# A change to a kernel

A Trainium2 kernel in Tile. Each change is traced through the code before it is run; then its result is given, and at the end why.

## The inputs

From the reference program:

~~~python
D_MODEL = 1024
BATCH = 1
SEQ = 1024
DEPTH = 1
DEC_BATCH = 1
DEC_SEQ = 1024
PAST_LEN = 128
F_WIDTH = D_MODEL
F_GROUPS = 4
F_GROUP_DIM = F_WIDTH // F_GROUPS
H_WIDTH = D_MODEL
H_ORDER = 2
N_DIR = 2
SHORT_CONV = 3
FILT_EMB = 33
FILT_BANDS = (FILT_EMB - 1) // 2
FILT_HIDDEN = 64
N_BRANCH = 2
RMS_EPS = 1e-6
DECAY_TARGET = 1e-2
FAST_DECAY_PCT = 0.3
SLOW_DECAY_PCT = 1.5
PROJ_COLS = 2 * F_WIDTH + (H_ORDER + 1) * H_WIDTH + H_WIDTH + N_BRANCH * D_MODEL
kernel_name = "fourier_hyena_gated_encoder"
_drawn_inputs = setup_inputs
def setup_inputs(seed: int = 0) -> dict:
    key = jax.random.key(seed)
    ks = jax.random.split(key, 20)
    f32 = jnp.float32
    nrm = lambda k, shape, s: jax.random.normal(k, shape, f32) * s
    base_decay = jnp.abs(jnp.linspace(math.log(DECAY_TARGET) / FAST_DECAY_PCT,
                                      math.log(DECAY_TARGET) / SLOW_DECAY_PCT,
                                      H_WIDTH, dtype=f32))
    decay = jnp.broadcast_to(base_decay, (DEPTH, N_DIR, H_ORDER, H_WIDTH))
    decay = decay + nrm(ks[11], (DEPTH, N_DIR, H_ORDER, H_WIDTH), 0.1)
    return {
        "x_prompt": nrm(ks[0], (BATCH, SEQ, D_MODEL), 1.0),
        "x_sample": nrm(ks[1], (DEC_BATCH, DEC_SEQ, D_MODEL), 1.0),
        "g_pre": 1.0 + nrm(ks[2], (DEPTH, D_MODEL), 0.02),
        "w_in": nrm(ks[3], (DEPTH, D_MODEL, PROJ_COLS), D_MODEL ** -0.5),
        "w_short": nrm(ks[4], (DEPTH, SHORT_CONV, 3 * H_WIDTH), SHORT_CONV ** -0.5),
        "filt_w1": nrm(ks[5], (DEPTH, FILT_EMB, FILT_HIDDEN), FILT_EMB ** -0.5),
        "filt_b1": nrm(ks[6], (DEPTH, FILT_HIDDEN), 0.1),
        "filt_freq1": 1.0 + nrm(ks[7], (DEPTH, FILT_HIDDEN), 0.05),
        "filt_w2": nrm(ks[8], (DEPTH, FILT_HIDDEN, FILT_HIDDEN), FILT_HIDDEN ** -0.5),
        "filt_b2": nrm(ks[9], (DEPTH, FILT_HIDDEN), 0.1),
        "filt_freq2": 1.0 + nrm(ks[10], (DEPTH, FILT_HIDDEN), 0.05),
        "filt_w3": nrm(ks[12], (DEPTH, FILT_HIDDEN, N_DIR * H_ORDER * H_WIDTH),
                       FILT_HIDDEN ** -0.5),
        "filt_decay": decay,
        "hyena_d": nrm(ks[13], (DEPTH, H_ORDER, H_WIDTH), 0.1),
        "w_fourier_out": nrm(ks[14], (DEPTH, F_WIDTH, D_MODEL), F_WIDTH ** -0.5),
        "w_hyena_out": nrm(ks[15], (DEPTH, H_WIDTH, D_MODEL), H_WIDTH ** -0.5),
        "b_merge": nrm(ks[16], (DEPTH, N_BRANCH * D_MODEL), 0.01),
        "w_out": nrm(ks[17], (DEPTH, D_MODEL, D_MODEL), D_MODEL ** -0.5),
        "g_post": 1.0 + nrm(ks[18], (DEPTH, D_MODEL), 0.02),
    }
def setup_inputs(seed=0):
    import zlib
    import numpy as np
    out = dict(_drawn_inputs(seed))
    spreads = {}
    factors = {'w_short': 4.295,
     'filt_w1': 6.69,
     'filt_b1': 8.0,
     'filt_freq1': 8.0,
     'filt_w2': 6.327,
     'filt_b2': 8.0,
     'filt_freq2': 8.0,
     'filt_w3': 6.168,
     'filt_decay': 8.0,
     'hyena_d': 3.872,
     'w_hyena_out': 4.272,
     'b_merge': 8.0,
     'g_post': 12.266,
     'w_fourier_out': 3.627}
    for name, (base, spread) in spreads.items():
        noise = np.random.default_rng([zlib.crc32(name.encode()), seed]).standard_normal(out[name].shape)
        drawn = base * np.exp(spread * noise) if base else spread * noise
        out[name] = __import__('jax').numpy.asarray(drawn.astype(out[name].dtype))
    for name, factor in factors.items():
        out[name] = (out[name] * factor).astype(out[name].dtype)
    return out
~~~

## The kernel

This version passes the check below. Parts that the changes do not touch are left out, as marked.

~~~python
import math
from contextlib import ExitStack
import numpy as np
import concourse.bass as bass
import concourse.tile as tile
from concourse import mybir
F32 = mybir.dt.float32
F32R = mybir.dt.float32r
I32 = mybir.dt.int32
AF = mybir.ActivationFunctionType
ALU = mybir.AluOpType
MUL, ADD, SUB = ALU.mult, ALU.add, ALU.subtract
P = 128
D = 1024
L = 1024
NB = 2
C8 = math.sqrt(0.5)
RMS_EPS = 1e-6
BANDS = 16
def _round12(x):
    u = np.ascontiguousarray(x, np.float32).view(np.uint32).astype(np.uint64)
    lsb = (u >> 12) & 1
    u = (u + 0x7FF + lsb) & 0xFFFFF000
    return u.astype(np.uint32).view(np.float32)
def _hl(x):
    h = _round12(x)
    l = _round12(x - h.astype(np.float64))
    return np.ascontiguousarray(np.stack([h, l], axis=1))
PAIRS = [(0, 0), (4, 0), (1, 0), (1, 1), (2, 0), (2, 1), (3, 0), (3, 1)]
# ... lines 30 to 113 left out
NH = 6
NF = 8
IOFF = {}
# ... lines 117 to 120 left out
INVW = _o
GROUPS = [(0, (0, 1)), (2, (4, 5)), (1, (2, 3)), (3, (6, 7))]
KOFF = {0: 0, 1: 8, 2: 16, 3: 24}
class Rooms:
    FIRST = ("q", "w3", "t1", "dec", "db", "x", "yl", "yh")
    def __init__(self, first, rest):
        self.first, self.rest = first, rest
    def tile(self, shape, dtype, tag, name, bufs):
        return (self.first if tag in self.FIRST else self.rest).tile(shape, dtype, tag=tag, name=name, bufs=bufs)
class K:
    def __init__(self, tc, a, dbg=None):
        self.tc, self.nc, self.a = tc, tc.nc, a
        self.dbg = dbg or {}
    def split(self, h, l, src, eng="pool", heng="act"):
        nc = self.nc
        if heng == "act":
            self.rounded = nc.scalar.copy(h, src)
        else:
            nc.vector.tensor_copy(h, src)
        self.left = self.sub(eng, l, src, h)
    def stt(self, eng, out, a, s, b, op0=MUL, op1=ADD):
        return self.nc.vector.scalar_tensor_tensor(out, a, s, b, op0=op0, op1=op1)
    def tt(self, eng, out, a, b, op):
        e = self.nc.gpsimd if eng == "pool" else self.nc.vector
        return e.tensor_tensor(out, a, b, op=op)
    def add(self, eng, out, a, b):
        self.tt(eng, out, a, b, ADD)
    def sub(self, eng, out, a, b):
        return self.tt(eng, out, a, b, SUB)
    def mul(self, eng, out, a, b):
        self.tt(eng, out, a, b, MUL)
    def mm(self, out, lhsT, rhs, start, stop, shared=False):
        return self.nc.tensor.matmul(out, lhsT, rhs, start=start, stop=stop, skip_group_check=shared)
    def setup(self, ctx):
        tc, nc, a = self.tc, self.nc, self.a
        self.cp = cp = ctx.enter_context(tc.tile_pool(name="cp", bufs=1))
        self.ps = ctx.enter_context(tc.tile_pool(name="ps", bufs=2, space=bass.MemoryType.PSUM))
        self.dr = ctx.enter_context(tc.tile_pool(name="dr", bufs=1, space=bass.MemoryType.DRAM))
        def ld(name, shape, src, eng=nc.sync):
            t = cp.tile(shape, F32, name=name)
            eng.dma_start(t, src)
            return t
        self.ident = ld("ident", [P, P], a["c_id"], nc.gpsimd)
        self.gpre = ld("gpre", [P, 8], a["g_pre"], nc.gpsimd)
        self.vec = cp.tile([P, 14], F32, name="vec")
        self.th = cp.tile([P, 48], F32, name="th")
        self.wsh = cp.tile([P, 72], F32, name="wsh")
        self.bm = cp.tile([P, 16], F32, name="bm")
        self.invn = cp.tile([P, 16], F32, name="invn")
        self.ones = cp.tile([P, 2], F32, name="ones")
        nc.gpsimd.memset(self.ones, 1.0)
        dr = self.dr
        def dt(name, shape, dtype=F32):
            return dr.tile(shape, dtype, name=name)
# ... lines 175 to 184 left out
    def open_mm(self, ctx, name):
        self.pm = ctx.enter_context(self.tc.tile_pool(name=name, bufs=2, space=bass.MemoryType.PSUM, reuse_waits="tile"))
    def psum(self, tag, bufs, name, n=512):
        return (self.pm if tag == "mm" else self.ps).tile([P, n], F32, tag=tag, name=name, bufs=bufs)
    def rstd(self, pool, out, ss, n):
        nc = self.nc
        m = pool.tile([P, n], F32, tag=f"rm{n}", name="rs_m", bufs=2)
        t = pool.tile([P, n], F32, tag=f"rt{n}", name="rs_t", bufs=2)
# ... lines 193 to 219 left out
    def hidden(self, layer, px, pf):
        nc, a = self.nc, self.a
        h = px.tile([P, 512], F32, tag="eo", name=f"hd_{layer}", bufs=2)
        z = px.tile([P, L], F32, tag="x", name="hd_z", bufs=3)[:, 0:512]
        if layer == 0:
            w = pf.tile([P, P], F32, tag="sst", name="hd_w", bufs=1)[0:66]
            self.hfb = px.tile([P, 4], F32, name="hd_fb", bufs=1)
# ... lines 227 to 230 left out
            y, k = [pf.tile([P, 512], F32, tag=f"{t}p0", name=f"s{t}", bufs=1 + (t == "p")) for t in "qp"]
        else:
            nc.sync.dma_start(z, self.d_h1)
            w = px.tile([P, P], F32, tag="xg", name="hd_w", bufs=2)
            nc.sync.dma_start(w, a["filt_w2"])
            t = px.tile([P, L], F32, tag="x", name="syk", bufs=3)
# ... lines 237 to 241 left out
    def norm(self, b, px, pf):
        tc, nc, a = self.tc, self.nc, self.a
        ss = px.tile([P, 8], F32, tag="ss", name=f"ss{b}")
        self.rs = rs = px.tile([P, 8], F32, tag="rs", name=f"rs{b}")
        self.diag = dg = px.tile([P, 8, P], F32, tag="dg", name=f"dg{b}", bufs=1)
        for m in range(8):
            x = px.tile([P, D], F32, tag="x", name=f"x{b}_{m}", bufs=3)
            with tc.issue_after(self.stored.ins):
                nc.sync.dma_start(x, a[f"x{b}"][m * P:(m + 1) * P, :])
            sq = px.tile([P, D], F32, tag="xg", name="sq", bufs=2)
# ... lines 252 to 257 left out
    ROWS = ((0, 7, 1, 6), (2, 5, 3, 4))
    def load_rows(self, h, px, pf):
        for m, t in zip(self.ROWS[h], (("ee0", "ee1", "oo0", "oo1"), ("fA", "fB", None, None))[h]):
            if t:
                x = pf.tile([P, D], F32, tag=t, name=f"x0_{m}", bufs=1)
            else:
                x = px.tile([P, D], F32, tag="x", name=f"x0_{m}", bufs=3)
            self.nc.sync.dma_start(x, self.a["x0"][m * P:(m + 1) * P, :])
            self.xs[m] = x
    def scale_rows(self, h, px, ss, rs):
        nc = self.nc
        q = slice(4 * h, 4 * h + 4)
        for j, m in enumerate(self.ROWS[h]):
            sq = px.tile([P, D], F32, tag="xg", name="sq", bufs=2)
# ... lines 272 to 279 left out
    def two_tiles(self, h, kp, px, fo):
        nc = self.nc
        ks = slice(2 * kp, 2 * kp + 2)
        xg = px.tile([P, 2, 514], F32, tag="xg", name=f"xg0_{h}{kp}", bufs=2)
# ... lines 284 to 298 left out
        eo = px.tile([P, 2, 2, 2, P], F32, tag="eo", name="eo", bufs=2)
# ... lines 300 to 306 left out
    def two_weights(self, px, pw, pf, W, kp):
        nc = self.nc
        we = px.tile([P, 2, 260], F32, tag="dg", name="wes", bufs=1)
        wo = pf.tile([P, 2, 256], F32, tag=f"qp{1 - kp % 2}", name="wos", bufs=1)
        g = lambda t: t.rearrange("p (a b) -> p a b", a=2)
        for j in range(2):
            k = 2 * kp + j
            w = pw.tile([P, 2, 2, 130], F32, tag="wfv", name="wfv", bufs=2)
# ... lines 315 to 317 left out
        for i, r in enumerate((we, wo)):
            self.split(*[p[:, 2 * kp:2 * kp + 2] for p in W[i]], r, "pool" if kp and i else "dve", "act")
    def first_half(self, pw, W, fo, px, pf, later):
        tc = self.tc
        self.xs = {}
        ss = px.tile([P, 8], F32, tag="ss", name="ss0")
        self.rs = rs = px.tile([P, 8], F32, tag="rs", name="rs0")
# ... lines 325 to 351 left out
    def xtile(self, b, k, px, fo):
        nc, a = self.nc, self.a
        xt = px.tile([P, 8, P], F32, tag="x", name=f"xk{b}_{k}", bufs=3)
        nc.sync.dma_start(xt, a[f"x{b}"].rearrange("(m p) c -> p m c", p=P)[:, :, k * P:(k + 1) * P])
        xg = px.tile([P, L + 2], F32, tag="xg", name=f"xg{b}_{k}", bufs=2)
# ... lines 357 to 364 left out
        eo = px.tile([P, 2, 2, 256], F32, tag="eo", name="eo", bufs=2)
        fw = xg[:, 0:512].rearrange("p (a r) -> p r a", r=2)
        bw = xg[:, 1024:512:-1].rearrange("p (a r) -> p r a", r=2)
        self.add("dve", eo[:, 0], fw, bw)
        self.sub("pool", eo[:, 1], fw, bw)
        self.split(fo["eh"][:, k], fo["el"][:, k], eo, "dve", "act")
        x5 = fo["x5"][:, k]
        self.split(x5[:, b:b + 33:32], x5[:, 2 + b:35 + b:32], xg[:, 512:513].to_broadcast([P, 2]), "dve", "dve")
    def open_weights(self, pw):
        return [[pw.tile([P, 8, n], F32R, tag=f"{t}{i}", name=f"{t}{i}", bufs=1) for i in range(2)]
                for t, n in (("we", 260), ("wo", 256))]
    def weights(self, pw, W, half, k):
        nc, a = self.nc, self.a
        w = pw.tile([P, 2, 2, 130], F32, tag="wfv", name="wfv", bufs=2)
        nc.sync.dma_start(w.rearrange("p a b c -> p (a b c)"), a["w_fv"][k * P:(k + 1) * P, half])
        we = pw.tile([P, 2, 130], F32, tag="wer", name="wer", bufs=2)
        wo = pw.tile([P, 2, 128], F32, tag="wor", name="wor", bufs=2)
        self.add("dve", we, w[:, :, 0], w[:, :, 1])
        self.sub("pool", wo, w[:, :, 0, 0:128], w[:, :, 1, 0:128])
        for r, t in ((we, W[0]), (wo, W[1])):
            self.split(t[0][:, k], t[1][:, k], r.rearrange("p a b -> p (a b)"), "pool" if r is wo else "dve", "act")
    def mm3(self, out, L_, R_, start, stop):
        self.mm(out, L_[0], R_[0], start, False)
        self.mm(out, L_[0], R_[1], False, False)
        return self.mm(out, L_[1], R_[0], False, stop)
    def pfv(self, p, e, m, k, W, fo):
        r, c0 = m // 2, P * (m % 2)
        self.mm3(p[:, :(260, 256)[e]], (fo["eh"][:, k, e, r, c0:c0 + P], fo["el"][:, k, e, r, c0:c0 + P]),
                 (W[e][0][:, k], W[e][1][:, k]), k == 0, k == 7)
    def operands(self, pf):
        return [[pf.tile([P, 4, n], F32R, tag=f"{t}{i}", name=f"{t}{i}", bufs=1) for i in range(2)]
                for t, n in (("ee", 260), ("oo", 256))]
    def keep(self, made, e, m, p):
        h, l = made[e]
        self.split(h[:, m], l[:, m], p[:, :(260, 256)[e]], "dve", "act")
    def fourier_half(self, b, half, W, fo, px, pf, made=None, begun={}):
        nc = self.nc
        WE, WO = W
        def pair(shape, tag, bufs=1):
            return [pf.tile(shape, F32R, tag=f"{tag}{i}", name=f"{tag}{i}", bufs=bufs) for i in range(2)]
        kept = (0, 2) if made else ()
        made = made or self.operands(pf)
        EE, OO = made
# ... lines 408 to 425 left out
        EX = fo["ex"]
# ... lines 427 to 433 left out
        def stage(np_, data, e, edge, out, tag):
# ... lines 435 to 441 left out
            ev = pf.tile([P, 258], F32, tag="sev", name="sev", bufs=1)[0:np_]
            st = pf.tile([P, 514], F32, tag="sst", name="sst", bufs=1)[0:np_]
# ... lines 444 to 457 left out
        PP = []
# ... lines 459 to 463 left out
        for g in range(2):
# ... lines 465 to 467 left out
            A = pf.tile([P, 1026], F32, tag="fA", name="fA", bufs=1)
            B = pf.tile([P, 1026], F32, tag="fB", name="fB", bufs=1)
            gg = 2 * half + g
            for n in range(2):
# ... lines 472 to 482 left out
                Ps = pf.tile([P, 258], F32, tag="fPs", name="fPs", bufs=2)
                Pm = pf.tile([P, 258], F32, tag="fPm", name="fPm", bufs=1)
# ... lines 485 to 499 left out
    def phase_fourier(self):
        tc, nc, a = self.tc, self.nc, self.a
        with ExitStack() as es:
            self.open_mm(es, "psf")
            px = es.enter_context(tc.tile_pool(name="px", bufs=1, reuse_waits="tile"))
            pw = es.enter_context(tc.tile_pool(name="fw", bufs=1, reuse_waits="tile"))
            pe = es.enter_context(tc.tile_pool(name="fe", bufs=1, reuse_waits="tile"))
            pc = es.enter_context(tc.tile_pool(name="fc", bufs=1, reuse_waits="tile"))
            pf = es.enter_context(tc.tile_pool(name="ff", bufs=1, reuse_waits="tile"))
            fo = {}
            fo["x5"] = pc.tile([P, 8, 36], F32R, name="x5")
            for t in ("r5", "r6"):
                fo[t] = pc.tile([P, 8], F32, name=t)
            fo["x5t"] = pc.tile([P, 260], F32R, name="x5t")
            fo["xx"] = pc.tile([P, 34], F32R, name="xx")
            fo["px"] = pc.tile([P, 514], F32R, name="px")
            fo["ex"] = [pc.tile([P, 4, 34], F32R, name=f"ex{i}") for i in range(2)]
            fo["seq"] = pc.tile([P, 2, 8 * 258], F32R, name="seq")
            fo["alt"] = pc.tile([P, 2 * 86], F32R, name="alt")
            fo["chan"] = pc.tile([P, 2, 3 * P], F32R, name="chan")
            fo["chx"] = pc.tile([P, 2, 2, P], F32R, name="chx")
# ... lines 521 to 531 left out
            for b in range(NB):
                fo["eh"] = pe.tile([P, 8, 2, 2, 256], F32R, tag="eh", name="eh")
                fo["el"] = pe.tile([P, 8, 2, 2, 256], F32R, tag="el", name="el")
                made, begun = None, {}
                if b == 0:
                    self.hidden(0, px, pf)
                    W = self.open_weights(pw)
# ... lines 539 to 544 left out
                for half in ((0, 1), (1, 0))[b]:
                    if b + half not in (0, 2):
                        W = self.open_weights(pw)
# ... lines 548 to 554 left out
    def butterfly(self, ws, xp, xm):
        nc = self.nc
        s = ws.tile([P, 2, 2, P], F32, tag="ez", name="bs", bufs=1)
        b02, b13 = [ws.tile([P, 8, P], F32, tag="b", name=n, bufs=2) for n in ("b02", "b13")]
        b0, b2, b1, b3 = b02[:, 0:4], b02[:, 4:8], b13[:, 0:4], b13[:, 4:8]
        out = {0: b0}
        def split(g, b):
            h = ws.tile([P, 4, P], F32R, tag="bh", name="bh", bufs=2)
            l = ws.tile([P, 4, P], F32R, tag="bl", name="bl", bufs=2)
            self.split(h, l, b, "dve", "act")
            out[g] = (h, l)
# ... lines 566 to 574 left out
        else:
            z = ws.tile([P, 2, 2, P], F32, tag="y", name="bs2", bufs=1)
# ... lines 577 to 594 left out
    def forward(self, g, pairs, B, name):
        X = self.psum("X", 2, name).rearrange("p (h r c) -> p h r c", h=2, r=2)
# ... lines 597 to 604 left out
        def tab(pr, k):
            o = (2 * (pr - 2) + k) * P
            return cf[:, 0, o:o + P], cf[:, 1, o:o + P]
# ... lines 608 to 611 left out
    def filter_rates(self, n, ct, ws, behind=None):
        nc, a = self.nc, self.a
        w3 = ws.tile([P, 256], F32, tag="w3", name="w3", bufs=1)
        nc.sync.dma_start(w3[0:64], a["filt_w3"][n, ct])
        nc.sync.dma_start(w3[64:128], a["filt_w3"][n, ct])
        dec = ws.tile([P, 256], F32, tag="dec", name="dec", bufs=1)
        nc.sync.dma_start(dec, a["filt_decay"][n, ct].partition_broadcast(P))
        with self.tc.issue_after(behind.ins) if behind else ExitStack():
            nc.scalar.activation(dec, dec, AF.Abs)
        return w3, dec
    def filter_taps(self, n, ct, rates, ws):
        nc, a = self.nc, self.a
        w3, dec = rates
        w3s = ws.tile([P, 4, 256], F32R, tag="t1", name="w3s", bufs=1)
        w3h, w3l = w3s[:, 0], w3s[:, 1]
        self.split(w3h, w3l, w3, "dve", "act")
        T = [ws.tile([P, 2, 2, 2, P], F32, tag="x", name=f"T{i}", bufs=4) for i in range(2)]
        acc = ws.tile([P, 2, 2, P], F32, tag="yl", name="acc", bufs=2)
        accf = acc.rearrange("p a d c -> p (a d c)")
        for m in range(4):
            ps = self.psum("T", 2, "pft")
            ex = ws.tile([P, 512], F32, tag="yh", name="ex", bufs=2)
# ... lines 634 to 644 left out
        db = ws.tile([P, P], F32, tag="db", name="db", bufs=1)
# ... lines 646 to 657 left out
    def filter_spectrum(self, n, ct, T, ws):
        nc = self.nc
        E = ws.tile([P, 4, 2, P], F32, tag="t4", name="fE", bufs=2)
        O = ws.tile([P, 4, 2, P], F32, tag="t4", name="fO", bufs=2)
# ... lines 662 to 664 left out
        xp = ws.tile([P, 2, 4, P], F32, tag="q", name="xp", bufs=2)
        xm = ws.tile([P, 2, 4, P], F32, tag="u", name="xm", bufs=1)
# ... lines 667 to 670 left out
        B = self.butterfly(ws, xp, xm)
        for g, pairs in GROUPS:
            X = self.forward(g, pairs, B[g], "pXf")
            kt = ws.tile([P, 8, P], F32, tag="k", name="kt", bufs=2)
            tmp = ws.tile([P, 2, 2, P], F32, tag="tt", name="ktmp", bufs=4)
# ... lines 676 to 682 left out
            else:
                for i, pr in enumerate(pairs):
                    R, I = X[:, i, 0], X[:, i, 1]
# ... lines 686 to 690 left out
                    if i == 0:
                        t2 = ws.tile([P, P], F32, tag="y", name="kt2", bufs=1)
                        nc.scalar.activation(t2, R, AF.Copy, scale=th(4))
                        self.stt("dve", kt[:, 1], I, th(5), t2)
                    else:
                        nc.scalar.mul(kt[:, 3], kt[:, 2], -1.0)
            o = KOFF[g] * P
            dk = self.d_k[n][ct][:, o:o + 8 * P].rearrange("p (a b) -> p a b", a=8)
            nc.sync.dma_start(dk[:, 0:4], kt[:, 0:4])
            for r in range(2):
                nc.sync.dma_start(dk[:, 4 + r::2], kt[:, 4:6])
    def open_x(self, ctx):
        self.wp = ctx.enter_context(self.tc.tile_pool(name="wp", bufs=1, reuse_waits="tile"))
        self.xp = ctx.enter_context(self.tc.tile_pool(name="xp", bufs=1, reuse_waits="tile"))
    def load_x(self, b, ks=range(8)):
        nc = self.nc
        if 0 in ks:
            self.xh, self.xl = [], []
        for k in ks:
            h = self.xp.tile([P, L], F32R, tag=f"xh{k}", name=f"xh{b}_{k}", bufs=1)
            l = self.xp.tile([P, L], F32R, tag=f"xl{k}", name=f"xl{b}_{k}", bufs=1)
            r = l.bitcast(F32)
            nc.sync.dma_start(r, self.d_x[b][k])
            self.split(h, l, r, "dve", "act")
            self.xh.append(h)
            self.xl.append(l)
    def inproj(self, sec, mt, b=None):
        nc, a = self.nc, self.a
        ps = self.psum("mm", 2, "pin", L)
        for q in range(2):
            s = slice(512 * q, 512 * q + 512)
            h = self.wp.tile([P, 4, P], F32R, tag="wh", name="wh", bufs=2)
            l = self.wp.tile([P, 4, P], F32R, tag="wl", name="wl", bufs=2)
            parts = [t.rearrange("p a b -> p (a b)") for t in (h, l)]
            kept = self.d_w[sec - 1][mt] if b is not None else None
            if b:
                for t, k in zip(parts, kept):
                    nc.sync.dma_start(t.bitcast(F32), k[:, s])
            else:
                r = self.wp.tile([P, 512], F32, tag="w", name="wr", bufs=2)
                nc.sync.dma_start(r, a["w_in"][sec, mt][:, s])
                self.split(*parts, r, "pool", "act")
                if kept:
                    for t, k in zip(parts, kept):
                        nc.gpsimd.dma_start(k[:, s], t.bitcast(F32))
            for n in range(2):
                for kk in range(4):
                    k = 4 * q + kk
                    s = slice(512 * n, 512 * n + 512)
                    self.mm3(ps[:, s], (h[:, kk], l[:, kk]), (self.xh[k][:, s], self.xl[k][:, s]), k == 0, k == 7)
        return ps
    def conv(self, sec, ct, ws, name, b):
        nc = self.nc
        ps = self.inproj(sec, ct, b)
        out = ws.tile([P, L], F32, tag="u" if sec == 1 else "x", name=name, bufs=1 if sec == 1 else 4)
        w = lambda j: self.wsh[:, ((sec - 1) * 8 + ct) * 3 + j:((sec - 1) * 8 + ct) * 3 + j + 1]
        nc.scalar.activation(out, ps, AF.Copy, scale=w(1))
        self.stt("dve", out[:, 1:L], ps[:, 0:L - 1], w(0), out[:, 1:L])
        self.stt("dve", out[:, 0:L - 1], ps[:, 1:L], w(2), out[:, 0:L - 1])
        return out
    def spill_gate(self, b, sec, ct, ws):
        nc = self.nc
        ps = self.inproj(sec, ct)
        for n in range(2):
            s = slice(512 * n, 512 * n + 512)
            t = self.wp.tile([P, 512], F32, tag="gt", name="gt", bufs=3)
            if sec:
                nc.scalar.copy(t, ps[:, s])
            else:
                f = self.wp.tile([P, 512], F32, tag="gt", name="fz", bufs=3)
# ... lines 761 to 764 left out
    def conv_front(self, u, ws):
        nc = self.nc
        u4 = u.rearrange("p (n s) -> p n s", n=4)
        eo = ws.tile([P, 2, 4, P], F32, tag="t4", name="eo4", bufs=2)
        self.add("dve", eo[:, 0], u4[:, :, P:2 * P], u4[:, :, P - 1::-1])
        self.sub("dve", eo[:, 1], u4[:, :, P:2 * P], u4[:, :, P - 1::-1])
        xt = ws.tile([P, 2, 4, P], F32, tag="t4", name="xt", bufs=2)
# ... lines 772 to 777 left out
    def conv_back(self, n, ct, B, ws):
        nc = self.nc
        ci = self.cinv
        T = {}
        for g, pairs in GROUPS:
            X = self.forward(g, pairs, B[g], "pX")
            kt = ws.tile([P, 8, P], F32, tag="k", name="k", bufs=2)
            o = KOFF[g] * P
            nc.sync.dma_start(kt.rearrange("p a b -> p (a b)"), self.d_k[n][ct][:, o:o + 8 * P])
            t = ws.tile([P, 2, 2, 2, P], F32, tag="t1", name="t", bufs=1)
# ... lines 788 to 790 left out
            Y = ws.tile([P, 2, 2, P], F32, tag="y" if g else "yl", name="y" if g else "y0", bufs=1 if g else 2)
            self.add("dve", Y, t[:, 0], t[:, 1, :, ::-1])
            if g == 0:
# ... lines 794 to 798 left out
                T[0] = ws.tile([P, 512], F32, tag="tt", name="T0s", bufs=4)
# ... lines 800 to 804 left out
            yh = ws.tile([P, 2, 2, P], F32R, tag="yh", name="yh", bufs=2)
            yl = ws.tile([P, 2, 2, P], F32R, tag="yl", name="yl", bufs=2)
# ... lines 807 to 809 left out
            for r in range(2):
                for i, pr in enumerate(pairs):
                    w = (yh[:, i, r], yl[:, i, r])
                    o = IOFF[pr]
                    if r == 0:
                        out = T4[:, 0::3]
                        R = [ci[:, hl, o + P:o + 3 * P].rearrange("p (a b) -> p a b", a=2) for hl in range(2)]
                    else:
                        out = T4[:, 1:3]
                        R = [ci[:, hl, o:o + 2 * P].rearrange("p (a b) -> p a b", a=2) for hl in range(2)]
                    self.ended = self.mm3(out, w, R, i == 0, i == 1)
            def tt(name):
                return ws.tile([P, 512], F32, tag="tt", name=name, bufs=4)
# ... lines 823 to 825 left out
            elif g == 3:
                S_, D_ = tt("S"), T[1]
                self.add("dve", S_, T[1], Tp)
                self.sub("dve", D_, T[1], Tp)
                ez = ws.tile([P, 2, 256], F32, tag="ez", name="ez", bufs=1)
                self.sub("dve", ez[:, 0], D_[:, 0:256], S_[:, 256:512])
                self.add("dve", ez[:, 1], D_[:, 0:256], S_[:, 256:512])
            else:
                U, V = tt("U"), T[0]
                self.add("dve", U, T[0], Tp)
                self.sub("dve", V, T[0], Tp)
        q = ws.tile([P, 4, 2, P], F32, tag="q", name="q", bufs=2)
# ... lines 838 to 842 left out
        y = ws.tile([P, 4, 256], F32, tag="q", name="yc", bufs=2)
# ... lines 844 to 846 left out
    def gate(self, n, ct, y, g):
        c = n * 8 + ct
        self.stt("dve", g, y, self.invn[:, c:c + 1], g, MUL, MUL)
        return g
    def phase_main(self, nct=8, nb=NB, nf=16):
        tc, nc, a = self.tc, self.nc, self.a
        with ExitStack() as es:
            pool = lambda n: es.enter_context(tc.tile_pool(name=n, bufs=1, reuse_waits="tile"))
            self.open_mm(es, "psm")
            mf, wa, wb, mi = pool("mf"), pool("wa"), pool("wb"), pool("mi")
            ws = Rooms(wa, wb)
            self.load_x(0, range(4))
            self.hid = ws.tile([P, L], F32R, tag="q", name="hid", bufs=2)
            hid = ws.tile([P, L], F32, tag="q", name="hidr", bufs=2)
# ... lines 861 to 868 left out
            self.cfw0 = mf.tile([P, 4 * P], F32, name="cfw0")
            self.cfwd = mf.tile([P, 2, 12 * P], F32R, name="cfwd")
# ... lines 871 to 878 left out
            for i in range(nf):
# ... lines 880 to 886 left out
                if i == 2:
                    self.cinv = mi.tile([P, 2, INVW], F32R, name="cinv")
                    self.cin0 = mi.tile([P, 4 * P], F32, name="cin0")
                    nc.sync.dma_start(self.cin0, a["c_in0"])
                if i in (2, 4, 6):
                    s = slice((2, 4, 6).index(i) * INVW // 3, ((2, 4, 6).index(i) + 1) * INVW // 3)
                    nc.gpsimd.dma_start(self.cinv[:, :, s], a["c_inv"][:, :, s])
            self.branches(nb, nct, ws)
    def branches(self, nb, nct, ws):
        tc, nc = self.tc, self.nc
        steps = []
        for b in range(nb):
            steps.append((b, 0, 0))
            for c in range(1, nct):
# ... lines 901 to 903 left out
        Z, X, G = {}, {}, {}
        def front(i):
            b, n, c = steps[i]
            src = self.conv(1, c, ws, "v", b) if n == 0 else Z.pop(c)
            return self.conv_front(src, ws)
        def gates(i):
            b, n, c = steps[i]
            x = self.conv(2 + n, c, ws, f"x{n + 1}", b)
            if n and b == 0:
                early = c < NH
                ps = None if early else self.inproj(4, c)
                sg = [self.wp.tile([P, 512], F32, tag="gt", name="sg", bufs=3) for q in range(2)]
# ... lines 916 to 923 left out
        def close(i):
            if i in G:
                sg, early = G.pop(i)
                for q in range(2):
                    s = slice(512 * q, 512 * q + 512)
                    if early:
                        with tc.issue_after(self.rounded.ins):
                            nc.scalar.activation(sg[q], sg[q], AF.Silu)
                    self.mul("pool", X[i][:, s], X[i][:, s], sg[q])
        B = front(0)
        gates(0)
        for i, (b, n, c) in enumerate(steps):
# ... lines 936 to 943 left out
            B = nxt
# ... lines 945 to 956 left out
    def times(self, p, A, B, first):
        for k in range(4):
            h, l = A[0][:, k], A[1][:, k]
            for j, (w, x) in enumerate(((h, B[k][0]), (h, B[k][1]), (l, B[k][0]))):
                m = self.mm(p, w, x, first and k + j == 0, k + j == 5, True)
                if k + j == 0:
                    self.tc.keep_in_program_order(m)
    def sums(self, s, r):
        self.sub("dve", s[:, 0::2], r[:, 0:2], r[:, 1::2])
        self.stt("dve", s[:, 1], s[:, 0], -1.0, r[:, 3], MUL, SUB)
        self.add("dve", s[:, 3], s[:, 1], r[:, 2])
    PLAIN = [(5, 0), (5, 1), (6, 0), (6, 1), (5, 2), (5, 3), (6, 2), (6, 3), (5, 4), (5, 5), (6, 4), (6, 5)]
    def phase_gates(self):
        tc, nc, a = self.tc, self.nc, self.a
        wp, b = self.wp, 1
        jobs = [(s, c) for c in range(0, 8, 2) for s in (0, 4, 5, 6) if (s, c) not in self.PLAIN]
        with ExitStack() as es:
            pool = lambda n: es.enter_context(tc.tile_pool(name=n, bufs=1, reuse_waits="tile"))
            self.open_mm(es, "psg")
            gs, gw, gr = pool("gs"), pool("gw"), pool("gr")
            def prepare(sec, c):
                r = gr.tile([P, 4, 512], F32, tag="raw", name="wraw", bufs=2)
                for i in range(2):
                    nc.gpsimd.dma_start(r[:, 2 * i:2 * i + 2].rearrange("p a b -> p (a b)"), a["w_in"][sec, c + i])
                s = gw.tile([P, 4, 512], F32, tag="sum", name="wsum", bufs=1)
                A = {}
                def parts(n, pool, tags, src, bufs):
                    h, l = [pool.tile([P, 4, P], F32R, tag=t, name=t, bufs=bufs) for t in tags]
                    self.split(h.rearrange("p a b -> p (a b)"), l.rearrange("p a b -> p (a b)"), src, "dve", "act")
                    A[n] = h, l
                parts("11", wp, ("wh", "wl"), r[:, 0], 2)
                parts("12", wp, ("wh", "wl"), r[:, 1], 2)
                self.add("dve", s[:, 0:2], r[:, 2].unsqueeze(1).to_broadcast([P, 2, 512]), r[:, 3::-3])
                self.add("dve", s[:, 2], s[:, 0], r[:, 0])
                parts("s2", gw, ("s2h", "s2l"), s[:, 2], 1)
                h, l = [gw.tile([P, 2, 4, P], F32R, tag=t, name=t, bufs=1) for t in ("s13h", "s13l")]
                f = lambda t: t.rearrange("p s a b -> p s (a b)")
                self.split(f(h), f(l), s[:, 0:2], "dve", "act")
                A["s1"], A["s3"] = (h[:, 0], l[:, 0]), (h[:, 1], l[:, 1])
                self.add("dve", s[:, 3], s[:, 2], r[:, 1])
                parts("s4", gw, ("s4h", "s4l"), s[:, 3], 1)
                parts("22", gw, ("a2h", "a2l"), r[:, 3], 1)
                return A
            A = prepare(*jobs[0])
            TH, TL = [], []
            for k in range(4):
                r = gr.tile([P, 4, 512], F32, tag="raw", name="xraw", bufs=2)
                for i in range(2):
                    nc.sync.dma_start(r[:, 2 * i:2 * i + 2].rearrange("p a b -> p (a b)"), self.d_x[b][k + 4 * i])
                s = gw.tile([P, 4, 512], F32, tag="sum", name="xsum", bufs=1)
                self.sums(s, r)
                h, l = [gs.tile([P, 4, 512], F32R, tag=f"{t}{k}", name=f"{t}{k}", bufs=1) for t in ("th", "tl")]
                self.split(h, l, s, "dve", "act")
                TH.append(h)
                TL.append(l)
            own = lambda k, n: (slice(0, 512), slice(512, 1024))[n]
            block = lambda i, n: [(self.xh[4 * i + k][:, own(k, n)], self.xl[4 * i + k][:, own(k, n)]) for k in range(4)]
            B11, B21, B22 = block(0, 0), block(1, 0), block(1, 1)
            T1, T2, T3, T4 = [[(TH[k][:, j], TL[k][:, j]) for k in range(4)] for j in range(4)]
            def out(sec, c, n, p, q, op):
                s = slice(512 * n, 512 * n + 512)
                t = wp.tile([P, 512], F32, tag="gt", name="gt", bufs=3)
                if q is not None:
                    self.tt("dve", t, p, q, op)
                if sec in (0, 4):
                    f = gw.tile([P, 512], F32, tag="f", name="fz", bufs=3)
                    nc.sync.dma_start(f, (self.d_sh if sec else self.d_fz)[b][c][:, s])
                    nc.scalar.activation(t, p if q is None else t, AF.Silu)
                    self.mul("dve", t, t, f)
                elif q is None:
                    nc.scalar.copy(t, p)
                nc.sync.dma_start(self.d_g[b][sec][c][:, s], t)
            def kept(p, own=False, last=False):
                if own or last:
                    t = gw.tile([P, 512], F32, tag="u" if own else "f", name="u" if own else "v", bufs=1 if own else 3)
                else:
                    t = wp.tile([P, 512], F32, tag="w", name="m", bufs=2)
                copied = nc.scalar.copy(t, p)
                if own:
                    self.copied = copied
                return t
            def first(A):
                pa, pb = self.psum("mm", 4, "pg"), self.psum("X", 2, "pg")
                self.times(pa, A["11"], B11, True)
                m1 = kept(pa)
                self.times(pb, A["12"], B21, True)
                return pa, pb, m1
            pa, pb, m1 = first(A)
            for i, (sec, c) in enumerate(jobs):
                out(sec, c, 0, pb, m1, ADD)
                self.times(pa, A["s2"], T2, False)
                u = kept(pa, True)
                pc = self.psum("T", 2, "pg")
                self.times(pc, A["s3"], T3, True)
                self.times(pa, A["s1"], T1, False)
                v = kept(pa, last=i + 1 == len(jobs))
                out(sec, c + 1, 1, pc, v, SUB)
                last = (A, pa, pc, u)
                if i + 1 < len(jobs):
                    A = prepare(*jobs[i + 1])
                    pa, pb, m1 = first(A)
                A_, pa_, pc_, u = last
                if i + 1 < len(jobs):
                    self.times(pa_, A_["s4"], B22, False)
                    out(sec, c, 1, pa_, None, None)
                else:
                    pd = self.psum("X", 2, "pg")
                    self.times(pd, A_["s4"], B22, True)
                    out(sec, c, 1, pd, v, ADD)
                self.times(pc_, A_["22"], T4, False)
                out(sec, c + 1, 0, pc_, u, SUB)
    def phase_out(self):
        tc, nc, a = self.tc, self.nc, self.a
        wp, xp = self.wp, self.xp
        units = [(b, half) for b in range(NB) for half in range(2)]
        with ExitStack() as es:
            pool = lambda n: es.enter_context(tc.tile_pool(name=n, bufs=1, reuse_waits="tile"))
            self.open_mm(es, "pso")
            bl, sp, oc, sc, op = pool("bl"), pool("sp"), pool("oc"), pool("sc"), pool("op")
            self.nw, self.fetched = 0, None
            def operand(i, nm, k):
                b, half = units[i]
                src = (self.d_g[b][0] if nm == "f" else self.d_g[b][4] if b else self.d_sh[b])[k][:, 512 * half:512 * half + 512]
                t = xp.tile([P, 2, 512], F32R, tag=f"x{'hl'[k // 4]}{k % 4 + 4 * (nm == 'h')}", name=f"s{nm}{k}", bufs=1)
                nc.sync.dma_start(t[:, 1].bitcast(F32), src)
                return t
            def rounded(t):
                self.split(t[:, 0], t[:, 1], t[:, 1].bitcast(F32), "dve", "act")
                return t[:, 0], t[:, 1]
            def weight(w, dt, q):
                own = self.nw % 3 == 2
                self.nw += 1
                pool, nb = (op, 1) if own else (wp, 2)
                r = pool.tile([P, 512], F32, tag="w", name="wr", bufs=nb)
                nc.gpsimd.dma_start(r, a[w][dt][:, 512 * q:512 * q + 512])
                h = pool.tile([P, 4, P], F32R, tag="wh", name="wh", bufs=nb)
                l = pool.tile([P, 4, P], F32R, tag="wl", name="wl", bufs=nb)
                self.split(h.rearrange("p a b -> p (a b)"), l.rearrange("p a b -> p (a b)"), r, "dve", "act")
                self.weighed, self.weighed2 = self.rounded, self.left
                return h, l
            def project(i, nm, w, dt, S):
                ps = self.psum("mm", 4, f"py{nm}")
                for q in range(2):
                    h, l = weight(w, dt, q)
                    for kk in range(4):
                        k = 4 * q + kk
                        self.mm3(ps, (h[:, kk], l[:, kk]), S[k], k == 0, k == 7)
                return ps
            def ahead(i, nm, dt):
                S_ = S.setdefault((i, nm), [])
                with tc.issue_after(self.weighed.ins):
                    if dt:
                        S_[-1] = rounded(S_[-1])
                if dt < 8:
                    with tc.issue_after(self.fetched.ins) if self.fetched else ExitStack():
                        S_.append(operand(i, nm, dt))
            def gated(i, dt, ps, sec, bias, out):
                b, half = units[i]
                g = wp.tile([P, 512], F32, tag="gt", name="g", bufs=3)
                self.fetched = nc.sync.dma_start(g, self.d_g[b][sec][dt][:, 512 * half:512 * half + 512])
                with tc.issue_after(self.weighed.ins):
                    self.opened = nc.scalar.activation(g, g, AF.Sigmoid, bias=self.bm[:, bias:bias + 1])
                out = g if out is None else out
                self.mul("dve", out, ps, g)
                return out
            BH, BL, TH, TL = [], [], [], []
            def beside(i, dt):
# ... lines 1124 to 1139 left out
            def load(k):
                r = sc.tile([P, 4, 512], F32, tag="raw", name="oraw", bufs=1)
                for i in range(2):
                    nc.sync.dma_start(r[:, 2 * i:2 * i + 2].rearrange("p a b -> p (a b)"),
                                      a["w_out"][(k + 4 * i) * P:(k + 4 * i + 1) * P])
                return r
            def blocks(k, r):
                s = sc.tile([P, 4, 512], F32, tag="sum", name="osum", bufs=1)
                h, l = [bl.tile([P, 3, 512], F32R, tag=f"{t}{k}", name=f"{t}{k}", bufs=1) for t in ("bh", "bl")]
                self.split(h[:, 0], l[:, 0], r[:, 0], "dve", "act")
                self.split(h[:, 1:3], l[:, 1:3], r[:, 2:4], "dve", "act")
                BH.append(h)
                BL.append(l)
                self.sums(s, r)
                return s
            def sums(k, s):
                h, l = [bl.tile([P, 2, 512], F32R, tag=f"{t}{k}", name=f"{t}{k}", bufs=1) for t in ("th", "tl")]
                self.split(h, l, s[:, 1:3], "dve", "act")
                TH.append(h)
                TL.append(l)
                for j in range(2):
                    nc.sync.dma_start(self.d_t[j][:, k], s[:, 3 * j])
            T1, T4 = [], []
            def sum1():
                h, l = [sc.tile([P, 4, 512], F32R, tag=t, name=n, bufs=1) for t, n in (("raw", "t1h"), ("sum", "t1l"))]
                nc.sync.dma_start(l.bitcast(F32), self.d_t[0])
                return h, l
            def sum4(k):
                h, l = [sp.tile([P, 512], F32R, tag=f"yf{2 * k + j}", name=f"t4{'hl'[j]}{k}", bufs=1) for j in range(2)]
                nc.sync.dma_start(l.bitcast(F32), self.d_t[1][:, k])
                T4.append((h, l))
            with tc.issue_after(self.copied.ins):
                S = {(0, "f"): [rounded(operand(0, "f", k)) for k in range(8)]}
            gp = oc.tile([P, D], F32, name="gp")
            nc.sync.dma_start(gp, a["g_post"][0].partition_broadcast(P))
            for i, (b, half) in enumerate(units):
                Yf = []
                for dt in range(8):
                    ps = project(i, "f", "w_fo", dt, S[i, "f"])
                    ahead(i, "h", dt)
                    y = sp.tile([P, 512], F32, tag=f"yf{dt}", name=f"yf{dt}", bufs=1)
# ... lines 1181 to 1186 left out
                        ahead(i + 1, "f", dt)
                    g = gated(i, dt, ps, 6, 8 + dt, None)
                    self.add("dve", Yf[dt], Yf[dt], g)
                    nc.sync.dma_start(self.d_m[i][:, :, dt], Yf[dt].rearrange("p (t c) -> p t c", t=4))
                    beside(i, 8 + dt)
                    if i == 3 and dt % 2 == 1:
                        sum4(dt // 2)
                if i + 1 < len(units):
                    ahead(i + 1, "f", 8)
            block = lambda j: [(BH[k][:, j], BL[k][:, j]) for k in range(4)]
            T = [[(TH[k][:, j], TL[k][:, j]) for k in range(4)] for j in range(2)]
            self.last_rows(units, block(0), block(1), block(2), T1, T[0], T[1], T4, gp, op)
    def last_rows(self, units, B11, B21, B22, T1, T2, T3, T4, gp, op):
        tc, nc, a = self.tc, self.nc, self.a
        wp, xp = self.wp, self.xp
        jobs = [(u, t) for u in range(4) for t in (0, 2)]
        f = lambda t: t.rearrange("p a b -> p (a b)")
        def prepare(i):
            u, t = jobs[i]
            R = [xp.tile([P, 2, 512], F32, tag=g, name="mraw", bufs=1) for g in (("xl1", "xl2"), ("xl6", "xl7"))[i % 2]]
            for j in range(2):
                nc.gpsimd.dma_start(f(R[j]), self.d_m[u][:, t + j].rearrange("p a b -> p (a b)"))
            (r0, r1), (r2, r3) = [(r[:, 0], r[:, 1]) for r in R]
            A = {}
            def parts(n, src, h, l):
                self.split(f(h), f(l), src, "dve", "act")
                A[n] = h, l
            def xpair(tag):
                t = xp.tile([P, 2, 4, P], F32R, tag=tag, name="m" + tag, bufs=1)
                return t[:, 0], t[:, 1]
            for n, r, pool, nb in (("11", r0, op, 1), ("12", r1, wp, 2)):
                parts(n, r, *[pool.tile([P, 4, P], F32R, tag=t, name=t, bufs=nb) for t in ("wh", "wl")])
            s13 = xp.tile([P, 2, 512], F32, tag="xl3", name="ms13", bufs=1)
            s2, s4 = [wp.tile([P, 512], F32, tag="gt", name=n, bufs=3) for n in ("ms2", "ms4")]
            self.add("dve", s13[:, 0], r2, r3)
            self.add("dve", s2, s13[:, 0], r0)
            parts("s2", s2, *xpair("xh0"))
            self.add("dve", s13[:, 1], r2, r0)
            h, l = [xp.tile([P, 2, 4, P], F32R, tag=t, name="m" + t, bufs=1) for t in ("xh1", "xh2")]
            g = lambda t: t.rearrange("p s a b -> p s (a b)")
            self.split(g(h), g(l), s13, "dve", "act")
            A["s1"], A["s3"] = (h[:, 0], l[:, 0]), (h[:, 1], l[:, 1])
            self.add("dve", s4, s2, r1)
            parts("s4", s4, *xpair("xh3"))
            parts("22", r3, *xpair("xl0"))
            return A
        def kept(p, own=False):
            t = wp.tile([P, 512], F32, tag="gt" if own else "w", name="u" if own else "m", bufs=3 if own else 2)
            self.copied = nc.scalar.copy(t, p)
            return t
        def first(A):
            pa, pb = self.psum("mm", 4, "po"), self.psum("X", 2, "po")
            self.times(pa, A["11"], B11, True)
            m1 = kept(pa)
            self.times(pb, A["12"], B21, True)
            return pa, pb, m1
        A = prepare(0)
        pa, pb, m1 = first(A)
        for i, (u, t) in enumerate(jobs):
            b, half = units[u]
            row = [512 * half + P * (t + j) for j in range(2)]
            o, x = [], []
            ss = op.tile([P, 2, 2], F32, tag="ss", name="ss", bufs=2)
            for j in range(2):
                x.append(xp.tile([P, D], F32, tag=f"xl{4 + j}", name="xr", bufs=1))
                nc.sync.dma_start(x[j], a[f"x{b}"][row[j]:row[j] + P, :])
                o.append(xp.tile([P, D], F32, tag=f"xh{4 + 2 * (i % 2) + j}", name="o", bufs=1))
            def half_row(j, n, p, q, op2, eng):
                s = slice(512 * n, 512 * n + 512)
                sq = op.tile([P, 512], F32, tag="w", name="sq", bufs=1)
                if q is None:
                    nc.scalar.activation(sq, p, AF.Square, accum_out=ss[:, j, n:n + 1])
                    self.mul("dve", o[j][:, s], p, gp[:, s])
                else:
                    self.tt("dve", o[j][:, s], p, q, op2)
                    nc.scalar.activation(sq, o[j][:, s], AF.Square, accum_out=ss[:, j, n:n + 1])
                    self.mul(eng, o[j][:, s], o[j][:, s], gp[:, s])
            def finish(*rows):
                n = len(rows)
                s1 = op.tile([P, n], F32, tag=f"s{n}", name="s1", bufs=2)
                rs = op.tile([P, n], F32, tag=f"rs{n}", name="rs", bufs=2)
                nc.vector.tensor_tensor(s1, ss[:, rows[0]:rows[-1] + 1, 0], ss[:, rows[0]:rows[-1] + 1, 1], op=ADD)
                self.rstd(op, rs, s1, n)
                for q, j in enumerate(rows):
                    for n in (1, 0):
                        s = slice(512 * n, 512 * n + 512)
                        self.stt("dve", o[j][:, s], o[j][:, s], rs[:, q:q + 1], x[j][:, s], MUL, ADD)
                        nc.sync.dma_start(a[f"y{b}"][row[j]:row[j] + P, s], o[j][:, s])
            half_row(0, 0, pb, m1, ADD, "pool")
            self.times(pa, A["s2"], T2, False)
            w = kept(pa, True)
# ... lines 1278 to 1281 left out
            v = kept(pa)
            half_row(1, 1, pc, v, SUB, "pool")
            last, kept_v = (A, pa, pc), self.copied
            if i + 1 < len(jobs):
                with tc.issue_after(fetched.ins):
                    A = prepare(i + 1)
# ... lines 1288 to 1307 left out
def _chan_order():
    o = []
    for g in range(4):
        o.append(256 * g + np.arange(P))
        o.append(256 * g + np.concatenate([[128], 256 - np.arange(1, P)]))
    return np.concatenate(o)
def _arrange(inp):
    A = np.ascontiguousarray
# ... lines 1316 to 1347 left out
def _body(tc, a):
    with ExitStack() as ctx:
        k = K(tc, a)
        k.setup(ctx)
        k.phase_fourier()
        k.open_x(ctx)
        k.phase_main()
        k.phase_gates()
        k.phase_out()
def kernel(**inputs):
# ... lines 1358 to 1365 left out
    for n, v in arrs.items():
        feed[f"in_{n}"] = v
        a[n] = nc.dram_tensor(f"in_{n}", v.shape, mybir.dt.from_np(v.dtype), kind="ExternalInput").ap()
    for b in range(NB):
        a[f"y{b}"] = nc.dram_tensor(f"y{b}", (L, D), F32, kind="ExternalOutput").ap()
# ... lines 1371 to 1375 left out
~~~

## The check

Each version is built for the chip and then run in the instruction-level simulator with its race detector on. The run must end, and the outputs must be finite and agree with the reference within bounds. A version can fail by a data race, a semaphore race, a deadlock, NaN or inf, wrong values, a read of memory that it has not written, or a refusal by the build. The simulator fills memory that was never written with NaN and refuses most reads of bytes that still belong to an earlier tile. Tile gives a tile its slot at its first write; tiles of one tag take their slots in the order in which the code first writes them, while other ready work may be reordered; a deadlock over slots is found when the kernel is built.

## Change 1, to the kernel above

~~~diff
--- before.py
+++ after.py
@@ -719,8 +719,8 @@
         ps = self.psum("mm", 2, "pin", L)
         for q in range(2):
             s = slice(512 * q, 512 * q + 512)
-            h = self.wp.tile([P, 4, P], F32R, tag="wh", name="wh", bufs=2)
-            l = self.wp.tile([P, 4, P], F32R, tag="wl", name="wl", bufs=2)
+            h = self.wp.tile([P, 4, P], F32R, tag="wh", name="wh", bufs=3)
+            l = self.wp.tile([P, 4, P], F32R, tag="wl", name="wl", bufs=3)
             parts = [t.rearrange("p a b -> p (a b)") for t in (h, l)]
             kept = self.d_w[sec - 1][mt] if b is not None else None
             if b:
@@ -984,8 +984,8 @@
                     h, l = [pool.tile([P, 4, P], F32R, tag=t, name=t, bufs=bufs) for t in tags]
                     self.split(h.rearrange("p a b -> p (a b)"), l.rearrange("p a b -> p (a b)"), src, "dve", "act")
                     A[n] = h, l
-                parts("11", wp, ("wh", "wl"), r[:, 0], 2)
-                parts("12", wp, ("wh", "wl"), r[:, 1], 2)
+                parts("11", wp, ("wh", "wl"), r[:, 0], 3)
+                parts("12", wp, ("wh", "wl"), r[:, 1], 3)
                 self.add("dve", s[:, 0:2], r[:, 2].unsqueeze(1).to_broadcast([P, 2, 512]), r[:, 3::-3])
                 self.add("dve", s[:, 2], s[:, 0], r[:, 0])
                 parts("s2", gw, ("s2h", "s2l"), s[:, 2], 1)
@@ -1089,8 +1089,8 @@
                 pool, nb = (op, 1) if own else (wp, 2)
                 r = pool.tile([P, 512], F32, tag="w", name="wr", bufs=nb)
                 nc.gpsimd.dma_start(r, a[w][dt][:, 512 * q:512 * q + 512])
-                h = pool.tile([P, 4, P], F32R, tag="wh", name="wh", bufs=nb)
-                l = pool.tile([P, 4, P], F32R, tag="wl", name="wl", bufs=nb)
+                h = wp.tile([P, 4, P], F32R, tag="wh", name="wh", bufs=3)
+                l = wp.tile([P, 4, P], F32R, tag="wl", name="wl", bufs=3)
                 self.split(h.rearrange("p a b -> p (a b)"), l.rearrange("p a b -> p (a b)"), r, "dve", "act")
                 self.weighed, self.weighed2 = self.rounded, self.left
                 return h, l
@@ -1214,8 +1214,8 @@
             def xpair(tag):
                 t = xp.tile([P, 2, 4, P], F32R, tag=tag, name="m" + tag, bufs=1)
                 return t[:, 0], t[:, 1]
-            for n, r, pool, nb in (("11", r0, op, 1), ("12", r1, wp, 2)):
-                parts(n, r, *[pool.tile([P, 4, P], F32R, tag=t, name=t, bufs=nb) for t in ("wh", "wl")])
+            for n, r in (("11", r0), ("12", r1)):
+                parts(n, r, *[wp.tile([P, 4, P], F32R, tag=t, name=t, bufs=3) for t in ("wh", "wl")])
             s13 = xp.tile([P, 2, 512], F32, tag="xl3", name="ms13", bufs=1)
             s2, s4 = [wp.tile([P, 512], F32, tag="gt", name=n, bufs=3) for n in ("ms2", "ms4")]
             self.add("dve", s13[:, 0], r2, r3)
~~~

### Trace

1. The diff, hunk by hunk.
 - `inproj`: the tags `wh` and `wl` in `wp` go from `bufs=2` to `bufs=3`, same shape `[P, 4, P]` F32R.
 - `phase_gates.prepare`: the `parts("11", ...)` and `parts("12", ...)` calls pass 3 instead of 2 for the same tags of `wp`.
 - `phase_out.weight`: `h` and `l` always come from `wp` with 3 slots. The raw tile `r` still alternates between `op` (1 slot) and `wp` (2 slots).
 - `last_rows.prepare`: "11" moves from `op` to `wp`, and both "11" and "12" use 3 slots.
 - No PSUM tag, DRAM tile or index changes.

2. Slot counts of one tag. Printed allocations of `wh`/`wl` in `wp` are the four above, and all now say 3. In `op` the tags have no printed user left. `pool, nb` in `weight` is still used by `r = pool.tile([P, 512], F32, tag="w", name="wr", bufs=nb)`, so no name is dangling. In `last_rows` the loop `for n, r in (("11", r0), ("12", r1))` no longer binds `pool, nb`, and `parts` takes only `n, src, h, l`. `beside` and parts of `last_rows` are left out and are not guessed at. Names and counts close.

3. Space in `phase_main`. One `wh` tile is 4 x 128 x 4 = 2048 bytes per partition, so `wp` grows by 2 x 2048 = 4096 bytes while `op` is not open. In bytes per partition:
 - `cp`, printed tiles, each rounded to 32 bytes: 512 + 32 + 64 + 192 + 288 + 64 + 64 + 32 = 1248.
 - `wp`: `wh` 6144, `wl` 6144, `w` 4096, `gt` 6144 = 22528.
 - `xp`: 16 tiles of 4096 = 65536.
 - `wa`: `q` 8192, `w3` 1024, `t1` 4096, `dec` 1024, `db` 512, `x` 16384, `yl` 4096, `yh` 4096 = 39424.
 - `wb`: `ez` 2048, `b` 8192, `bh` 4096, `bl` 4096, `y` 2048, `t4` 8192, `u` 4096, `k` 8192, `tt` 8192 = 49152.
 - `mf`: `cfw0` 2048, `cfwd` 2 x 1536 x 4 = 12288, together 14336.
 - `mi`: `cin0` 2048, and `cinv` with 2 x INVW x 4. The use `ci[:, hl, o + P:o + 3 * P]` and `o:o + 2 * P` spans 3P per pair. If only the six pairs outside group 0 are stored, INVW is 2304 and `cinv` is 18432, so `mi` is 20480.
 The sum is 1248 + 22528 + 65536 + 39424 + 49152 + 14336 + 20480 = 212704.

4. Is that within the limit? The Trainium skill's SBUF page gives 224 KiB active less 16 KiB of DMA scratch, about 208 KiB, which is 212992. By that figure the printed tiles leave 288 bytes. The lines that compute INVW, lines 861 to 868 and 871 to 878 of `phase_main` and parts of `setup` are left out, so a further tile in `mf` or `cp` would matter. Nothing printed exceeds the limit, and the Rooms tags listed in `FIRST` are all accounted for. The question remains the tightest point of the change, without a printed overflow.

5. Space in `phase_gates`: `gs` holds 8 tiles of 8192 = 65536. `gw` holds `sum` 8192, `s2h`/`s2l` 4096, `s13h`/`s13l` 8192, `s4` 4096, `a2` 4096, `f` 6144, `u` 2048 = 36864. `gr` holds 16384. With `wp` 22528, `xp` 65536 and `cp` 1248 this is 208096, or about 4,700 under the limit. It fits.

6. Space in `phase_out`: `bl` has bh/bl 8 x 6144 = 49152 and th/tl 8 x 4096 = 32768; `sp` 16384; `oc` 4096; `sc` 16384; `op` `w` 2048 plus small statistics. With 22528 + 65536 + 1248 this is 210144 plus statistics of a few hundred bytes. The 4096 bytes added to `wp` are those removed from `op`, so the total is unchanged here.

7. `inproj` rotation. Trip q=0 takes one slot, q=1 a second, the next call's q=0 the third, and its q=1 one that has come free, likely that of the first q=0. The tile being replaced was read by the `mm3` calls of the first q=0, and for a kept section by `nc.gpsimd.dma_start(k[:, s], t.bitcast(F32))`. Both readers precede the new write in code, so the release waits on them and points backward. For `b` true the writer is a DMA instead of the split; the same release applies. No cycle and no unordered overwrite appears.

8. `phase_gates` rotation. `prepare(jobs[0])` takes two slots. The next `prepare` comes after `first(A)` of the current job, whose `times(pa, A["11"], ...)` and `times(pb, A["12"], ...)` are the last readers of those tiles. "11" of job 1 takes the third slot, "12" of job 1 replaces "11" of job 0. A middle trip and the last follow the same modulo 3 pattern. The references kept in `last` use only "s4" and "22", which live in `gw`. Closed.

9. `weight` rotation. Weight 0, 1, 2 formerly went to `wp`, `wp`, `op`; weight 3 reused weight 0's slot. Now weight n reuses the slot of n-3 in one tag, which is the same distance. The three `mm3` products of weight n-3 are issued in `project` before weight n is made. Across the phase boundary, the first three weights replace tiles of the last gate jobs, whose matmuls all lie earlier in code. The raw `r` is consumed by the `split` within the same call, so its unequal rotation does not touch `h` and `l`.

10. Could an `issue_after` edge turn a slot wait into a cycle? `self.weighed` is the rounding copy of the latest weight, and the printed blocks put later instructions (`rounded`, the Sigmoid) behind it. That copy waits for weight n-3's matmuls, whose operands `S[k]` were rounded behind an earlier `weighed`. Those edges run from earlier code to later code. `with tc.issue_after(self.copied.ins)` in `phase_out` likewise points to the gates' last copy. No backward edge is printed.

11. `last_rows` rotation. `prepare(0)` takes "11" and "12" after all weights, replacing tiles whose `mm3` calls are done in code order. `prepare(i + 1)` is called after job i's `first(A)`, so "11" of i+1 takes the third slot and "12" of i+1 takes the one of "11" of i. The later uses of `A` are "s2", "s1", "s3" and, by the pattern printed in the gates, "s4" and "22", all in `xp`. "11" formerly had a single slot, so the wait here is looser. Its `split` writes both halves before `times` reads them.

12. Values and legality. Each `h` and `l` is written in full by `self.split` or a DMA before the matmul reads it, shape and dtype are unchanged, and the accumulation flags are untouched. No PSUM bank is used differently.

13. Weighing. No ordering or data fault was found. The riskiest new access is the third `wh`/`wl` slot in `wp` during `phase_main`, where the printed tiles reach 212704 bytes of about 208 KiB; `cin0`, `cinv` and the listed tags close it only if the left-out lines add almost nothing. For reuse, `self.mm3(ps, (h[:, kk], l[:, kk]), S[k], k == 0, k == 7)` closes the rotation before a slot is rewritten. The forecast is a pass, with a build refusal for space as the main alternative.

Verdict before the run: it passes the check (chance of passing: 73 in 100).

### Result

The version passed the check.

## Why change 1 passed

A near version was refused by the build:

~~~text
ValueError: Not enough space for pool "mi" with 20 kb per partition, max_allocated=0 in MemoryType.SB. There was 18.125 kb per partition left
  Pool allocated at kernel.py:854
  line 1370, in kernel: _body(tc, a)
  line 1347, in _body: with ExitStack() as ctx:
~~~

From that version to this one (the hunks that bear on the fault; one other is left out):

~~~diff
--- before.py
+++ after.py
@@ -728,5 +728,5 @@
                     nc.sync.dma_start(t.bitcast(F32), k[:, s])
             else:
-                r = self.wp.tile([P, 512], F32, tag="w", name="wr", bufs=3)
+                r = self.wp.tile([P, 512], F32, tag="w", name="wr", bufs=2)
                 nc.sync.dma_start(r, a["w_in"][sec, mt][:, s])
                 self.split(*parts, r, "pool", "act")
@@ -1031,5 +1031,5 @@
                     t = gw.tile([P, 512], F32, tag="u" if own else "f", name="u" if own else "v", bufs=1 if own else 3)
                 else:
-                    t = wp.tile([P, 512], F32, tag="w", name="m", bufs=3)
+                    t = wp.tile([P, 512], F32, tag="w", name="m", bufs=2)
                 copied = nc.scalar.copy(t, p)
                 if own:
@@ -1085,9 +1085,11 @@
                 return t[:, 0], t[:, 1]
             def weight(w, dt, q):
-                pool, nb = wp, 3
+                own = self.nw % 3 == 2
+                self.nw += 1
+                pool, nb = (op, 1) if own else (wp, 2)
                 r = pool.tile([P, 512], F32, tag="w", name="wr", bufs=nb)
                 nc.gpsimd.dma_start(r, a[w][dt][:, 512 * q:512 * q + 512])
-                h = pool.tile([P, 4, P], F32R, tag="wh", name="wh", bufs=nb)
-                l = pool.tile([P, 4, P], F32R, tag="wl", name="wl", bufs=nb)
+                h = wp.tile([P, 4, P], F32R, tag="wh", name="wh", bufs=3)
+                l = wp.tile([P, 4, P], F32R, tag="wl", name="wl", bufs=3)
                 self.split(h.rearrange("p a b -> p (a b)"), l.rearrange("p a b -> p (a b)"), r, "dve", "act")
                 self.weighed, self.weighed2 = self.rounded, self.left
@@ -1230,5 +1232,5 @@
             return A
         def kept(p, own=False):
-            t = wp.tile([P, 512], F32, tag="gt" if own else "w", name="u" if own else "m", bufs=3)
+            t = wp.tile([P, 512], F32, tag="gt" if own else "w", name="u" if own else "m", bufs=3 if own else 2)
             self.copied = nc.scalar.copy(t, p)
             return t
~~~

The weak point is SBUF space in `phase_main`, where "wp", "xp", "wa", "wb", "mf" and "mi" are open together. The third slots of `wh` and `wl` raise "wp" from 18432 to 22528 bytes per partition.

The near version had those slots and also a third slot of tag "w": `bufs=3` in `inproj` and in `kept`, with `weight` taking `r` from "wp" as well. That makes "wp" 24576 bytes. Its message says "mi" needs 20 kb and 18.125 kb were left. One "w" tile is 2048 bytes, so `name="wr", bufs=2` leaves 20.125 kb: "mi" fits with 128 bytes to spare, by arithmetic on the message. `pool, nb = (op, 1) if own else (wp, 2)` keeps that count in `phase_out`.

The rule that decides, that a pool must fit in what is left per partition, comes from the message. The Trainium skill's SBUF page gives about 208 KiB usable.

Reuse at distance three is sound because each tile's matmuls stand in the code before its slot is written again: in `project`, weight n-3 is used up before weight n. The refused version was never simulated, so its ordering is not run.

On a chip. No chip run of this version is shown, and a pass in the simulator leaves that open.

The trace in hindsight. The forecast was right. Steps 3 and 4 decided it: 212704 bytes recounts, and the message confirms 20 kb for "mi". The 288 spare bytes were counted from 212992; the message implies 128, so the left-out lines did fit, which settles the doubt of steps 4 and 13.

Step 9 is false in "The three `mm3` products of weight n-3": `for kk in range(4)` makes four `mm3` calls, twelve matmuls. Step 10 is false in "points to the gates' last copy": `self.copied` is set only under `if own`, so it is the last `u`, and the copy for `v` comes later. Step 10 is also false for unit 0 in "rounded behind an earlier `weighed`": `S = {(0, "f"): [rounded(operand(0, "f", k)) for k in range(8)]}` stands under `tc.issue_after(self.copied.ins)`. None of these alters the outcome.

Step 3 guessed INVW as 2304, and step 11 took the later uses in `last_rows` from the gates' pattern.

To carry over. When a slot is added to a tag of a pool that stays open across phases, add up in bytes every pool open in the tightest phase, since one further 2048-byte slot was enough here for the build to refuse the kernel.
